# A change to a kernel

A Trainium2 kernel in raw Bass. Each change is traced through the code before it is run; then its result is given, and at the end why.

## The inputs

From the reference program:

~~~python
D_MODEL = 1024
BATCH = 1
SEQ = 256
DEPTH = 2
HEAD_DIM = 64
ROPE_THETA = 500000.0
ROPE_FRAC = 4
EPS = 1e-6
Q_BLOCK = 128
A_WIDTH = D_MODEL // 2
A_GROUPS = 4
A_GDIM = A_WIDTH // A_GROUPS
A_CHUNK = 128
B_HEADS = 8
B_QK_DIM = 32
B_V_DIM = 2 * B_QK_DIM
B_WIDTH = B_HEADS * B_V_DIM
C_WIDTH = D_MODEL // 2
C_KERNEL = 31
D_HEADS = 8
D_KV_GROUPS = 2
D_WIDTH = D_HEADS * HEAD_DIM
CMP_BLOCK = 32
CMP_STRIDE = 16
CMP_HIDDEN = 2 * HEAD_DIM
SLC_BLOCK = 64
SLC_TOPK = 16
WINDOW = 512
MEM_TOKENS = 256
M_HEADS = 4
M_WIDTH = M_HEADS * HEAD_DIM
MIX_WIDTH = A_WIDTH + B_WIDTH + M_WIDTH
EVEN_SPLITS = (A_WIDTH, A_WIDTH, A_WIDTH,
               2 * B_HEADS * B_QK_DIM, 2 * B_HEADS * B_QK_DIM, B_WIDTH, B_WIDTH,
               M_WIDTH, M_WIDTH)
ODD_SPLITS = (C_WIDTH, C_WIDTH, C_WIDTH,
              D_WIDTH, 6 * D_KV_GROUPS * HEAD_DIM, 3 * D_HEADS, D_WIDTH,
              M_WIDTH, M_WIDTH)
EVEN_IN = sum(EVEN_SPLITS)
ODD_IN = sum(ODD_SPLITS)
D_RNN = D_MODEL
def setup_inputs(seed=0):
    out = dict(first_inputs(seed))
    for name, value in second_inputs(seed + 1).items():
        if name != "x":
            out[name + "_2"] = value
    return out
def setup_inputs(seed=0):
    import zlib
    import numpy as np
    out = dict(_drawn_inputs(seed))
    spreads = {}
    factors = {'mem_norm': 7.841,
     'l0_a_vnorm': 4.243,
     'l0_b_qnorm': 2.963,
     'l0_b_knorm': 2.703,
     'l0_b_lk1': 2.986,
     'l0_b_lq2': 8.0,
     'l0_b_subln': 3.196,
     'l0_m_qnorm': 8.0,
     'l0_m_knorm': 8.0,
     'l1_c_conv_b': 3.689,
     'l1_c_norm': 3.106,
     'l1_d_qnorm': 7.143,
     'l1_d_knorm': 7.319,
     'l1_d_cmp_pos_k': 8.0,
     'l1_d_cmp_pos_v': 8.0,
     'l1_m_qnorm': 8.0,
     'l1_m_knorm': 8.0,
     'norm_mix_g_2': 2.896,
     'norm_ffn_g_2': 3.319,
     'lru_ba_2': 8.0,
     'lru_bx_2': 5.959,
     'kv_ada_b_2': 6.417,
     'kv_norm_g_2': 8.0,
     'mla_kv_latent_g_2': 8.0,
     'mla_q_latent_g_2': 8.0,
     'final_g_2': 2.812}
    for name, (base, spread) in spreads.items():
        noise = np.random.default_rng([zlib.crc32(name.encode()), seed]).standard_normal(out[name].shape)
        drawn = base * np.exp(spread * noise) if base else spread * noise
        out[name] = __import__('jax').numpy.asarray(drawn.astype(out[name].dtype))
    for name, factor in factors.items():
        out[name] = (out[name] * factor).astype(out[name].dtype)
    return out
~~~

## The kernel

This version passes the check below. Parts that the changes do not touch are left out, as marked.

~~~python
import math
from contextlib import ExitStack
import numpy as np
import concourse.bass as bass
# ... lines 5 to 10 stand in the diff
ACT = mybir.ActivationFunctionType
AX = mybir.AxisListType
P = 128
S = 256
NT = S // P
D = 1024
KD = D // P
EPS = 1e-6
NEG = -1e30
TINY = 1.1754944e-38
B_HEADS, B_DK, B_DV = 8, 32, 64
M_HEADS, HD = 4, 64
D_HEADS, D_GROUPS = 8, 2
A_GROUPS = 4
C_KERNEL, C_BLOCKS = 31, 4
CMP_BLOCK, CMP_STRIDE = 32, 16
N_CMP = (S - CMP_BLOCK) // CMP_STRIDE + 1
MIX = 1280
KMIX = MIX // P
LAM_INIT = 0.8 - 0.6 * math.exp(-0.3)
ROPE_THETA, ROPE_THETA_2 = 500000.0, 10000.0
EVEN_IN, ODD_IN = 4096, 3864
CONV_WIDTH, LRU_HEADS = 4, 4
MLA_HEADS, QK_NOPE, QK_ROPE, V_HEAD = 16, 64, 32, 64
QK = QK_NOPE + QK_ROPE
Q_LORA, KV_LORA = 384, 256
PEER_HEADS, N_KEYS, TOPK = 8, 128, 16
SLOTS = PEER_HEADS * TOPK
TWO_PI = 2.0 * math.pi
EVEN_RANGES = [(0, 1024, "gelu_tanh"), (1024, 1536, "silu"), (1536, 3072, "copy"), (3072, 3584, "silu"),
               (3584, 3840, "copy"), (3840, 4096, "silu")]
ODD_RANGES = [(0, 512, "copy"), (512, 1024, "sigmoid"), (1024, 1536, "silu"), (1536, 2816, "copy"),
              (2816, 2840, "sigmoid"), (2840, 3352, "silu"), (3352, 3608, "copy"), (3608, 3864, "silu")]
FUNCS = {"gelu_tanh": ACT.Gelu_apprx_tanh, "silu": ACT.Silu, "sigmoid": ACT.Sigmoid, "copy": ACT.Copy}
VECTORS = [("mem_norm", 8), ("l0_norm", 8), ("l1_norm", 8), ("l0_a_bs", 4), ("l1_c_conv_w", 124),
           ("l1_c_conv_b", 4), ("norm_mix_g_2", 16), ("norm_ffn_g_2", 16), ("kv_norm_g_2", 8),
           ("lru_conv_w_2", 32), ("lru_conv_b_2", 8), ("lru_ba_2", 8), ("lru_bx_2", 8),
           ("lru_lambda_2", 8), ("c_2", 8),
           ("ada_b_2", 96), ("kv_ada_b_2", 16)]
def rope_constants():
    pos = np.arange(S, dtype=np.float32)
    end = (np.arange(N_CMP) * CMP_STRIDE + CMP_BLOCK - 1).astype(np.float32)
    out = {}
    for name, p, half in (("rope4", pos, 4), ("rope8", pos, 8), ("ropec", end, 8)):
        inv = (np.float32(ROPE_THETA) ** (-np.arange(half, dtype=np.float32) / half)).astype(np.float32)
        ang = (p[:, None] * inv[None, :]).astype(np.float32)
        out[name] = np.concatenate([np.cos(ang), np.sin(ang)], axis=1).astype(np.float32)
    half = QK_ROPE // 2
    out["freqs"] = (np.float32(ROPE_THETA_2) ** (-np.arange(half, dtype=np.float32) / half)).astype(np.float32)
    return out
class Ordered:
    def __init__(self, own, counts):
        self.own, self.counts, self.eng = own, counts, None
    def on(self, eng):
        self.eng = eng
        return self
    def __call__(self, ins, sem=None, wait=True):
        sem = self.own if sem is None else sem
        ins.then_inc(sem, 1)
        n = self.counts.get(sem.num, 0) + 1
        self.counts[sem.num] = n
        if wait:
            self.eng.wait_ge(sem, n)
        return n
def build(nc, I, out, upto=99):
    ctx = ExitStack()
    counts = {}
    lasting = lambda name: ctx.enter_context(nc.semaphore(name))
    of_stage, cleared = [], []
    def sem(name):
        of_stage.append(nc.alloc_semaphore(name))
        return of_stage[-1]
    class StageBlock:
        def __enter__(self):
            self.block = nc.Block()
            return self.block.__enter__()
        def __exit__(self, *exc):
            self.block.__exit__(*exc)
            for s in cleared:
                nc.release_semaphore(s)
# ... lines 91 to 108 left out
    ident = place("ident", [P, P])
# ... lines 110 to 151 left out
    banks = [nc.alloc_psum_tensor(f"bank{i}", [P, 512], F32) for i in range(8)]
# ... lines 153 to 216 left out
    def acc_bank(g):
        return banks[g % 4]
# ... lines 219 to 242 left out
    class Modulation:
# ... lines 244 to 275 left out
        def turn(self, pe, upto_step):
            while (self.turned + 1) * KD <= upto_step:
# ... lines 278 to 281 left out
                for j in range(4):
                    last = nc.tensor.transpose(banks[4 + n % 2][:, j * P:(j + 1) * P],
                                               mod_acc[:, n % 2, j * P:(j + 1) * P], ident[:, :])
                last.then_inc(mod_turned, 1)
                self.turned += 1
        def reduce(self, f, dve, upto_step):
            while (self.reduced + 1) * KD <= upto_step:
                n = self.reduced
                dve.wait_ge(mod_turned, n + 1)
                f(nc.vector.tensor_reduce(MOD[:, 4 * n:4 * n + 4], banks[4 + n % 2][:, :].rearrange("p (a b) -> p a b", a=4),
# ... lines 292 to 308 left out
        before = lambda j: m0 + sum(plan[:max(j, 0)])
# ... lines 310 to 502 left out
    def norm_transpose(src, dst, jobs, width=D):
# ... lines 504 to 512 left out
        with StageBlock() as block:
            @block.scalar
            def _(act):
# ... lines 516 to 523 left out
                for k in range(1, K, 2):
                    act.wait_ge(tr_done, k + 1)
                    got = banks[4 + k % 4][:, 0:S]
# ... lines 527 to 534 left out
            def _(dve):
# ... lines 536 to 541 left out
                for k in range(0, K, 2):
                    dve.wait_ge(tr_done, k + 1)
                    got = banks[4 + k % 4][:, 0:S]
# ... lines 545 to 552 left out
            def _(pe):
                pe.wait_ge(xn_dve, 1)
                pe.wait_ge(xn_act, 1)
                for k in range(K):
# ... lines 557 to 559 left out
                    for t in range(NT):
                        last = nc.tensor.transpose(banks[4 + k % 4][:, t * P:(t + 1) * P],
                                                   xn[:, t, k * P:(k + 1) * P], ident[:, :])
                    last.then_inc(tr_done, 1)
        zone.at = mark
    def transpose_all(pieces, loads=()):
# ... lines 566 to 571 left out
        with StageBlock() as block:
# ... lines 573 to 576 left out
            def _(pe):
                if loads:
                    pe.wait_ge(small_loaded, v0)
                for i, (dst, src) in enumerate(pieces):
# ... lines 581 to 584 left out
                    nc.tensor.transpose(banks[i % 8][0:c, 0:r], src, ident[0:r, 0:r]).then_inc(tr_done, 1)
            def body(eng, who, get):
                f = get.on(eng)
                for i, (dst, src) in enumerate(pieces):
# ... lines 589 to 592 left out
                    if who == "a":
                        ins = nc.scalar.activation(dst, banks[i % 8][0:c, 0:r], ACT.Copy)
                    else:
                        ins = nc.vector.tensor_copy(dst, banks[i % 8][0:c, 0:r])
# ... lines 597 to 628 left out
                d = todo[i - 2][3]
                means = ss[0:p, 0, at[i - 2]]
                eng.wait_ge(dve_order, summed_last[i - 2])
                last = i - 2 == len(todo) - 1
                f(nc.vector.tensor_scalar(means, means, 1.0 / d, EPS, ALU.mult, ALU.add), mean_done if last else None,
                  wait=last)
        eng.wait_ge(dve_order, counts[dve_order.num])
        inverse_root(f, ss[0:p, 0, 0:c], ss[0:p, 1, 0:c], ss[0:p, 2, 0:c], mean_done, root_done, eng)
        scaled = None
        for i in range(len(todo) + 1):
            now = None
            if i < len(todo):
                src, dst, _, d = todo[i]
                G = src.shape[1]
                now = f(nc.vector.tensor_tensor(dst, src, ss[0:p, 1, at[i]].unsqueeze(2).broadcast_to([p, G, d]), ALU.mult),
                        wait=False)
            if i >= 1:
                src, dst, gain, d = todo[i - 1]
                G = src.shape[1]
                if len(gain.shape) == 2:
                    gain = gain[0:p].unsqueeze(1).broadcast_to([p, G, d])
                eng.wait_ge(dve_order, scaled)
                f(nc.vector.tensor_tensor(dst, dst, gain, ALU.mult), wait=i == len(todo))
            scaled = now
    def group_roots(f, eng, ss, todo, mean_done, root_done):
        p, c = todo[0][0].shape[0], sum(src.shape[1] for src, _, _, _ in todo)
        eng.wait_ge(mean_done, 1)
        f(nc.scalar.activation(ss[0:p, 1, 0:c], ss[0:p, 0, 0:c], ACT.Sqrt), root_done)
    def ropes(f, eng, todo, half, tmp):
        before = None
        room = tmp.shape[1] // 2
        used = [0, 0]
        for i in range(len(todo) + 1):
            now = None
            if i < len(todo):
                x, cos, sin = todo[i]
                p, G, _ = x.shape
                assert 4 * G * half <= room
                c = cos.unsqueeze(1).broadcast_to([p, G, half])
                s = sin.unsqueeze(1).broadcast_to([p, G, half])
                o = (i % 2) * room
                v = [tmp[0:p, o + a * G * half:o + (a + 1) * G * half].rearrange("p (g h) -> p g h", h=half) for a in range(4)]
                x1, x2 = x[:, :, 0:half], x[:, :, half:2 * half]
                if i >= 2:
                    eng.wait_ge(dve_order, used[i % 2])
                for out, a, b in ((v[0], x1, c), (v[1], x2, s), (v[2], x1, s), (v[3], x2, c)):
                    products = f(nc.vector.tensor_tensor(out, a, b, ALU.mult), wait=False)
                now = (x1, x2, v, products)
            if before is not None:
                x1, x2, v, products = before
                eng.wait_ge(dve_order, products)
                f(nc.vector.tensor_tensor(x1, v[0], v[1], ALU.subtract), wait=False)
                used[(i - 1) % 2] = f(nc.vector.tensor_tensor(x2, v[2], v[3], ALU.add), wait=i == len(todo))
            before = now
    def attention(units):
        if not stage():
            return
        mark = zone.at
        n = Stage.count
        room = HT[:, :, :]
        s_sb, p_sb = ([room[:, 4 * x + y, :] for y in range(4)] for x in range(2))
        s_bank = [banks[x] for x in (0, 1, 6, 7)]
        pt_sb = [zone("probs_t", [P, NT, P]) for _ in range(2)]
        st = zone("softmax_stats", [P, 8, 4])
        scored, maxed, exped, turned, pt_ready, pv_done, out_done, s_taken = (
            sem(f"att{n}_{x}") for x in ("scored", "maxed", "exped", "turned", "pt_ready", "pv_done", "out_done", "s_taken"))
        N = len(units)
        tiles = lambda u: [(k, min(P, u["nk"] - k * P)) for k in range((u["nk"] + P - 1) // P)]
        with StageBlock() as block:
            @block.tensor
            def _(pe):
                for i in range(N + 4):
                    if i < N:
                        u = units[i]
                        if i >= 4:
                            pe.wait_ge(s_taken, i - 3)
                        nc.tensor.matmul(s_bank[i % 4][:, 0:u["nk"]], u["qT"], u["kT"], start=True, stop=True)\
                            .then_inc(scored, 1)
                    if 3 <= i <= N + 2:
                        j, u = i - 3, units[i - 3]
                        pe.wait_ge(exped, j + 1)
                        if j >= 2:
                            pe.wait_ge(pt_ready, j - 1)
                        for k, m in tiles(u):
# ... lines 713 to 718 stand in the diff
                        if j >= 2:
                            pe.wait_ge(out_done, j - 1)
                        tl = tiles(u)
                        for k, m in tl:
                            last = nc.tensor.matmul(banks[4 + j % 2][:, 0:u["v"][0].shape[1]], pt_sb[j % 2][0:m, k, :],
                                                    u["v"][k], start=(k == 0), stop=(k == len(tl) - 1))
                        last.then_inc(pv_done, 1)
            @block.scalar
            def _(act):
                f = act_f.on(act)
                for i in range(N + 1):
                    if i < N:
                        u = units[i]
                        act.wait_ge(maxed, i + 1)
                        if i >= 4:
                            act.wait_ge(turned, i - 3)
                        f(nc.scalar.activation(p_sb[i % 4][:, 0:u["nk"]], s_sb[i % 4][:, 0:u["nk"]], ACT.Exp,
                                               bias=st[:, i % 8, 0:1], accum_out=st[:, i % 8, 1:2]), exped, wait=False)
                    if i >= 1:
                        j, u = i - 1, units[i - 1]
                        act.wait_ge(turned, j + 1)
                        if j >= 2:
                            act.wait_ge(pv_done, j - 1)
                        m = min(P, u["nk"])
                        w = len(tiles(u)) * P
                        f(nc.scalar.activation(pt_sb[j % 2][0:m, :, :].rearrange("p a b -> p (a b)")[:, 0:w],
                                               banks[2 + j % 2][0:m, 0:w], ACT.Copy), pt_ready, wait=False)
            @block.vector
            def _(dve):
                f = dve_f.on(dve)
                inverted = {}
                for i in range(N + 5):
                    if i < N:
                        u = units[i]
                        nk = u["nk"]
                        s = s_sb[i % 4][:, 0:nk]
                        dve.wait_ge(scored, i + 1)
                        if i >= 4:
                            dve.wait_ge(exped, i - 3)
                        if u["mask"] is None:
                            ins = nc.vector.tensor_scalar(s, s_bank[i % 4][:, 0:nk], u["scale"], None, ALU.mult)
                        else:
                            ins = nc.vector.scalar_tensor_tensor(s, s_bank[i % 4][:, 0:nk], u["scale"], u["mask"],
                                                                 ALU.mult, ALU.add)
                        f(ins, s_taken, wait=False)
                    if 1 <= i <= N:
                        m, u = i - 1, units[i - 1]
                        dve.wait_ge(s_taken, m + 1)
                        ins = nc.vector.tensor_reduce(st[:, m % 8, 0:1], s_sb[m % 4][:, 0:u["nk"]], AX.X, ALU.max, negate=True)
                        if u["guard"]:
                            low = f(ins, wait=False)
                        else:
                            f(ins, maxed, wait=False)
                    if i >= 3 and i - 3 < N:
                        r, u = i - 3, units[i - 3]
                        dve.wait_ge(exped, r + 1)
                        total, inv = st[:, r % 8, 1:2], st[:, r % 8, 2:3]
                        if u["guard"]:
                            f(nc.vector.tensor_scalar(total, total, TINY, None, ALU.max))
                        new_inverse = f(nc.vector.reciprocal(inv, total), wait=False)
                    else:
                        new_inverse = None
                    if 1 <= i <= N and units[i - 1]["guard"]:
                        neg_max = st[:, (i - 1) % 8, 0:1]
                        dve.wait_ge(dve_order, low)
                        f(nc.vector.tensor_scalar(neg_max, neg_max, 1e29, None, ALU.min), maxed, wait=False)
                    if i >= 4 and i - 4 < N and units[i - 4]["coef"] is not None:
                        c, u = i - 4, units[i - 4]
                        inv = st[:, c % 8, 2:3]
                        dve.wait_ge(dve_order, inverted[c])
                        inverted[c] = f(nc.vector.tensor_tensor(inv, inv, u["coef"], ALU.mult), wait=False)
                    if i >= 5:
                        j, u = i - 5, units[i - 5]
                        dve.wait_ge(dve_order, inverted[j])
                        dve.wait_ge(pv_done, j + 1)
                        inv = st[:, j % 8, 2:3]
                        bank = banks[4 + j % 2][:, 0:u["v"][0].shape[1]]
                        if u["add"]:
                            dve.wait_ge(out_done, j)
                            ins = nc.vector.scalar_tensor_tensor(u["out"], bank, inv, u["out"], ALU.mult, ALU.add)
# ... lines 799 to 856 left out
    def pool_constants(f, pool):
        f(nc.gpsimd.memset(ident[:, :], 0.0))
        f(nc.gpsimd.affine_select(out=ident[:, :], in_=ident[:, :], compare_op=ALU.not_equal, fill=1.0, base=0,
# ... lines 860 to 982 left out
    if Stage.count < upto:
# ... lines 984 to 987 left out
        def a_pe(f, pe):
            pe.wait_ge(wmask, 1)
            for t in range(NT):
                for g in range(A_GROUPS):
                    last = nc.tensor.matmul(banks[t][:, g * P:(g + 1) * P], wst[:, g, :],
                                            P0[:, t, 512 + g * P:512 + (g + 1) * P], start=True, stop=True)
                last.then_inc(z_done, 1)
        def a_dve(f, dve):
            for t in range(NT):
                dve.wait_ge(z_done, t + 1)
                for g in range(A_GROUPS):
                    c = slice(g * P, (g + 1) * P)
                    f(nc.vector.scalar_tensor_tensor(mix[:, t, c], banks[t][:, c], C("l0_a_bs", g),
# ... lines 1001 to 1088 left out
    def glu_and_conv(f, dve, j):
# ... lines 1090 to 1095 left out
        if j == TURN_AT + 1:
            for t in range(NT):
                dve.wait_ge(glu_turned, t + 1)
                f(nc.vector.tensor_copy(CT[:, :, PAD + t * P:PAD + (t + 1) * P],
                                        banks[6 + t][:, :].rearrange("p (b c) -> p b c", b=C_BLOCKS)))
# ... lines 1101 to 1113 left out
    def glu_transposes(pe, j):
        if j == TURN_AT:
            for t in range(NT):
                pe.wait_ge(glu_done, t + 1)
                for b in range(C_BLOCKS):
                    last = nc.tensor.transpose(banks[6 + t][:, b * P:(b + 1) * P], P1[:, t, b * P:(b + 1) * P], ident[:, :])
# ... lines 1120 to 1181 left out
    if Stage.count < upto:
# ... lines 1183 to 1197 left out
        def cmp_pe(f, pe):
# ... lines 1199 to 1201 left out
            for i in range(2):
                w = slots[p % 3][:, i * CMP_K * P:(i + 1) * CMP_K * P].rearrange("p (k h) -> p k h", h=P)
                pe.wait_ge(operand_ready, (i + 1) * CMP_BLOCK)
                for k in range(CMP_K):
                    last = nc.tensor.matmul(banks[4 + i][:, 0:n], w[:, k, :],
# ... lines 1207 to 1216 left out
        def cmp_act(f, act):
            for i in range(2):
                act.wait_ge(acc_ready, g0 + i + 1)
                f(nc.scalar.activation(HID[:, i, :, :].rearrange("p g n -> p (g n)"),
                                       banks[4 + i][:, 0:D_GROUPS * N_CMP], ACT.Silu), acc_free["a"], wait=False)
# ... lines 1222 to 1263 left out
    def gate_row(cols):
# ... lines 1265 to 1271 left out
        with StageBlock() as block:
            @block.vector
            def _(dve):
                f = dve_f.on(dve)
                f(nc.vector.memset(ones[:, :], 1.0))
                f(nc.vector.tensor_tensor(diag[:, :, :], ident[:, :].unsqueeze(1).broadcast_to([P, KD, P]),
                                          cols.unsqueeze(2).broadcast_to([P, KD, P]), ALU.mult), diag_ready)
                for i in range(2):
                    dve.wait_ge(row_ready, i + 1)
                    f(nc.vector.tensor_copy(GROW[:, i * 512:(i + 1) * 512], banks[i][:, :]), wait=False)
            @block.tensor
            def _(pe):
                pe.wait_ge(diag_ready, 1)
                for i in range(2):
                    nc.tensor.matmul(banks[i][:, :], ones[:, :],
# ... lines 1287 to 1397 left out
    def peer(l, q_name, gain, shift, gate_cols):
# ... lines 1399 to 1417 left out
        if stage():
# ... lines 1419 to 1425 left out
            with StageBlock() as block:
# ... lines 1427 to 1432 left out
                def _(pe):
                    for h in range(H):
# ... lines 1435 to 1443 left out
                        if h == 0:
                            pe.wait_ge(small_loaded, keys_loaded)
                            for j in range(2 * H):
                                last = nc.tensor.transpose(banks[4 + j // 4][:, (j % 4) * P:(j % 4 + 1) * P], SK[:, j, :],
                                                           ident[:, :])
# ... lines 1449 to 1455 left out
                        for i in range(2):
                            for t in range(NT):
                                c = (i * NT + t) * P
                                last = nc.tensor.matmul(banks[4 + g % 2][:, c:c + P], QT[:, g % 2, i, t * P:(t + 1) * P],
# ... lines 1460 to 1462 left out
                def _(act):
                    f = act_f.on(act)
                    nc.scalar.activation(HTH[:, :, :], HT[:, :, :], ACT.Copy).then_inc(high, 1)
                    for h in range(H):
# ... lines 1467 to 1471 left out
                        if h == 0:
                            for j in range(4):
                                act.wait_ge(keys_turned, j + 1)
                                nc.scalar.activation(SKT[:, 4 * j:4 * j + 4, :].rearrange("p a b -> p (a b)"),
                                                     banks[4 + j][:, :], ACT.Copy).then_inc(keys_t, 1)
# ... lines 1477 to 1480 left out
                        nc.scalar.activation(SC[:, g % 2, :, :, :].rearrange("p i t n -> p (i t n)"),
                                             banks[4 + g % 2][:, :], ACT.Copy).then_inc(sc_ready, 1)
# ... lines 1483 to 1621 left out
        if stage():
# ... lines 1623 to 1628 left out
            with StageBlock() as block:
# ... lines 1630 to 1652 left out
                def _(pe):
                    def step(n, s):
# ... lines 1655 to 1657 left out
                        for u in range(4):
                            last = nc.tensor.matmul(banks[s][:, u * P:(u + 1) * P], O2[:, s, u, :], O1[:, s, u, :],
# ... lines 1660 to 1667 left out
                def _(act):
# ... lines 1669 to 1674 left out
                    def store(n, s):
                        act.wait_ge(built, n + 1)
                        tok = slice(4 * n, 4 * n + 4) if type(n) is int else bass.ds(4 * n, 4)
                        nc.scalar.activation(G[:, :, tok], banks[s][:, :].rearrange("p (t e) -> p e t", t=4), ACT.Copy)\
# ... lines 1679 to 1701 left out
        if stage():
# ... lines 1703 to 1710 left out
            with StageBlock() as block:
# ... lines 1712 to 1724 left out
                def _(pe):
                    def turn(b, k, lap):
                        pe.wait_ge(u_loaded[k], 16 * lap + 16)
                        for half in range(2):
                            at_least(pe, ut_low, 2 * b - 1 + half)
                            for j in range(4):
                                c = 4 * half + j
                                last = nc.tensor.transpose(banks[half][:, j * P:(j + 1) * P],
                                                           UR[:, k, c * P:(c + 1) * P], ident[:, :])
                            last.then_inc(turned, 1)
                    def act_on(b, k):
                        at_least(pe, gelued, b - 1)
                        pe.wait_ge(ut_low, 2 * b + 2)
                        for n, (u, h) in enumerate(((UTH, HTH), (UTH, HTL), (UTL, HTH))):
                            for j in range(KD):
                                last = nc.tensor.matmul(banks[2 + k][:, 0:S], u[:, k, j, :], h[:, j, :],
                                                        start=(n + j == 0), stop=(n == 2 and j == KD - 1))
                        last.then_inc(acted, 1)
                    def apply(b, k, final):
                        pe.wait_ge(v_low, b + 1)
                        pe.wait_ge(weighted, b + 1)
                        for t in range(NT):
                            for n, (w, v) in enumerate(((WH, VH), (WH, VL), (WL, VH))):
                                for half in range(2):
                                    last = nc.tensor.matmul(banks[4 + 2 * t + half][:, :], w[:, t * P:(t + 1) * P],
# ... lines 1750 to 1753 left out
                    for i in range(4):
                        nc.tensor.matmul(banks[4 + i][:, :], WH[:, 0:P], HTH[:, 0:2, :].rearrange("p a b -> p (a b)"),
# ... lines 1756 to 1791 left out
                def _(act):
                    def split_u(b, s):
                        for half in range(2):
                            act.wait_ge(turned, 2 * b + 1 + half)
                            at_least(act, acted, b - 1)
                            nc.scalar.activation(UTH[:, s, 4 * half:4 * half + 4, :].rearrange("p a b -> p (a b)"),
                                                 banks[half][:, :], ACT.Copy).then_inc(ut_high, 1)
# ... lines 1799 to 1802 left out
                    def gelu(b, s):
                        act.wait_ge(acted, b + 1)
                        at_least(act, weighted, b - 1)
                        nc.scalar.activation(AA[:, s, :], banks[2 + s][:, 0:S], ACT.Gelu).then_inc(gelued, 1)
                    pipeline(act, split_u, split_v, gelu)
                @block.vector
                def _(dve):
# ... lines 1810 to 1812 left out
                    def split_u(b, s):
                        for half in range(2):
# ... lines 1815 to 1817 left out
                            nc.vector.tensor_tensor(UTL[:, s, c, :].rearrange("p a b -> p (a b)"), banks[half][:, :],
# ... lines 1819 to 1842 left out
        with StageBlock() as block:
# ... lines 1844 to 1848 left out
            def _(pe):
                for half in range(2):
                    pe.wait_ge(diag_ready, half + 1)
                    nc.tensor.matmul(banks[half][:, :], ones[:, :],
# ... lines 1853 to 1855 left out
            def _(act):
                for half in range(2):
                    act.wait_ge(row_ready, half + 1)
                    nc.scalar.activation(GROW[:, half * 512:(half + 1) * 512], banks[half][:, :], ACT.Copy)\
                        .then_inc(row_stored, 1)
            @block.vector
            def _(dve):
                f = dve_f.on(dve)
                f(nc.vector.memset(ones[:, :], 1.0))
                for half in range(2):
                    c = slice(4 * half, 4 * half + 4)
                    f(nc.vector.tensor_tensor(diag[:, c, :], ident[:, :].unsqueeze(1).broadcast_to([P, 4, P]),
                                              gate_cols[:, c].unsqueeze(2).broadcast_to([P, 4, P]), ALU.mult),
                      diag_ready, wait=False)
                for half in range(2):
# ... lines 1871 to 1874 left out
                    for t in range(NT):
                        f(nc.vector.tensor_tensor(gated_sum[:, t, :], banks[4 + 2 * t + half][:, :], GROW[:, c], ALU.mult),
# ... lines 1877 to 2035 left out
~~~

## The check

Each version is built for the chip and then run in the instruction-level simulator with its race detector on. The run must end, and the outputs must be finite and agree with the reference within bounds. A version can fail by a data race, a semaphore race, a deadlock, NaN or inf, wrong values, a read of memory that it has not written, or a refusal by the build. The simulator fills memory that was never written with NaN and refuses most reads of bytes that still belong to an earlier tile.

## Change 1, to the kernel above

~~~diff
--- before.py
+++ after.py
@@ -5,6 +5,7 @@
 from concourse import mybir
 F32 = mybir.dt.float32
 F32R = mybir.dt.float32r
+BF16 = mybir.dt.bfloat16
 I32 = mybir.dt.int32
 U32 = mybir.dt.uint32
 ALU = mybir.AluOpType
@@ -713,6 +714,8 @@
                             last = nc.tensor.transpose(banks[2 + j % 2][0:m, k * P:(k + 1) * P],
                                                        p_sb[j % 4][:, k * P:k * P + m], ident[:, :])
                         last.then_inc(turned, 1)
+                        filled = ident[:, :].bitcast(BF16)
+                        nc.tensor.matmul(banks[2 + j % 2][:, S:2 * S], filled[:, 0:P], filled[:, 0:2 * P], start=True, stop=True)
                     if i >= 4:
                         j, u = i - 4, units[i - 4]
                         pe.wait_ge(pt_ready, j + 1)
~~~

### Trace

1. The diff, hunk by hunk.
- Hunk 1 adds the name `BF16 = mybir.dt.bfloat16`.
- Hunk 2, in `attention`, TensorE block, after `last.then_inc(turned, 1)`: adds `filled = ident[:, :].bitcast(BF16)` and one matmul into `banks[2 + j % 2][:, S:2 * S]` with `start=True, stop=True`. It reads `ident` in SBUF, writes columns 256..511 of banks 2 and 3, and carries no increment and no wait.

2. Operand legality. `ident` is `[P, P]`, used as the identity of fp32 transposes; `place` is left out. As fp32 it has 512 bytes per partition, so the bf16 view is [128, 256]. `filled[:, 0:P]` is a 128×128 stationary operand, and `filled[:, 0:2 * P]` a moving operand of 256 columns. The output is fp32 [128, 256], bytes 1024..2047 of one bank. Shapes agree and the output stays inside one 2 KiB bank.

3. Is the source written and finite? `pool_constants` runs `nc.gpsimd.memset(ident[:, :], 0.0)` and then `affine_select` with `fill=1.0`. The word 0x3F800000 reads as the bf16 pair 0.0 and 1.0, so all products are finite. The transposes just before, on the same engine, already read `ident`, so its writer is ordered.

4. Does the write hit bytes that are read? The transposes write `banks[2 + j % 2][0:m, k * P:(k + 1) * P]`. ScalarE reads `banks[2 + j % 2][0:m, 0:w]` with `w = len(tiles(u)) * P`. `pt_sb` is `[P, NT, P]`, so `w` is at most 256. The filler's columns 256..511 are disjoint from both by address.

5. Does `start=True` harm an accumulation? The Trainium skill, "PSUM — Partial Sum Buffer", states that the first-matmul flag clears the written-bits of the bank, not the data. Banks 2 and 3 hold only transposes in this stage. The accumulating groups are in `banks[4 + j % 2]` and open with `start=(k == 0)`. The transposed data survives.

6. Neighbours on TensorE. The order in trip i is: score matmul i, transposes of j = i − 3 with `turned` on the last one, the filler, then the value matmuls of j = i − 4 behind `pe.wait_ge(pt_ready, j + 1)`. The increment of `turned` sits on the transpose before the filler. The filler therefore starts at or after the moment ScalarE is released.

7. Does anything order the filler against ScalarE's copy of the same bank?
- i = 3, j = 0, bank 2: `pe.wait_ge(exped, 1)`, transposes, `turned` = 1, then the filler writes bank 2, partitions 0..127. ScalarE at its i = 1 passes `act.wait_ge(turned, 1)` and reads `banks[2][0:m, 0:w]`. With j = 0 it has no `pv_done` wait. TensorE has not waited on `pt_ready` at all before the filler; its first such wait, `pt_ready >= 1`, comes in trip i = 4, after the filler.
- i = 4, j = 1, bank 3: `turned` = 2, the filler writes bank 3, ScalarE copies bank 3 after `turned >= 2` alone. Same gap.
- Middle, j = 5, bank 3 (for N above 5): TensorE waits `pt_ready >= 4`, which covers the copy of unit 3 only. ScalarE waits `turned >= 6` and `pv_done >= 4`. `pv_done` = 4 comes from unit 3's matmuls in trip i = 7, issued before filler 5 in trip i = 8. Neither wait covers the filler.
- Last, i = N + 2, j = N − 1: ScalarE waits `turned >= N` and `pv_done >= N − 2`, the latter raised in trip N + 1. Open again.
The filler writes all four quadrants, and the copy reads partitions 0..m−1, so quadrant 0 is shared for any m. The same skill page states that two engines on one bank and quadrant at once collide even on disjoint columns, and that colliding readers mostly get wrong data. The pair is unordered in every trip.

8. Remaining places. The next transposes into the same bank (j + 2) follow the filler on TensorE, and the Trainium skill, "TensorE: Matmul & The Clock Gate", states that matmuls start and end in program order. The last filler precedes the matmul that raises the final `pv_done`, so its end is covered. No semaphore count changes, so no wait becomes unsatisfiable. The callers of `attention` and the `stage()` test are left out.

9. Weighing. The operands are legal by shape, the values are finite and the bytes disjoint. The one fault found is step 7: a TensorE write to bank 2 or 3 with no order against ScalarE's read of that bank. It is present from j = 0 of the first attention stage, whatever the timing. The check names a PSUM bank conflict among its data races, so the run is expected to fail there, at the filler into bank 2 against the copy of `banks[2][0:m, 0:w]`.

Verdict before the run: it fails with a data race (chance of passing: 10 in 100).

### Result

The version failed with a data race.

~~~text
PsumBankConflict: PSUM bank conflict (core 0): Activation READ(bank2) and the earlier PE WRITE(bank2) both use PSUM bank 2, partitions 0-31, and nothing orders them: the earlier instruction is PE instruction #593 and engine Activation is only synchronized with PE instructions through #592.
Prior Instruction I-2434 :  PE Matmult out=[dt.float32@bank2_set+256:[[512, 128], [1, 256]]] in=[dt.bfloat16@ident_52_set:[[256, 128], [1, 256]], dt.bfloat16@ident_52_set:[[256, 128], [1, 128]]] start_tensor_calc=True stop_tensor_calc=True tile_size=(128, 128) tile_position=(0, 0) 
Current Instruction I-2835 : ACT Activation wait:S[att15_turned]>=1 out=[dt.float32@probs_t_32_2422_set:[[256, 128], [1, 128]]] in=[dt.float32@bank2_set:[[512, 128], [1, 128]], 0, 1, 0] func=ActivationFunctionType.Copy  update:S[att15_pt_ready]++1
~~~

## Trying a fix

Step 7 found it: filler j = 0 is the message's PE #593, writing bank 2 from column 256, while ScalarE's copy waits `att15_turned` >= 1, which covers PE only through #592. The filler must precede the increment of `turned`, yet follow the `pt_ready` wait, so it belongs before the transposes.

~~~diff
--- before.py
+++ after.py
@@ -711,10 +711,10 @@
                         if j >= 2:
                             pe.wait_ge(pt_ready, j - 1)
+                        filled = ident[:, :].bitcast(BF16)
+                        nc.tensor.matmul(banks[2 + j % 2][:, S:2 * S], filled[:, 0:P], filled[:, 0:2 * P], start=True, stop=True)
                         for k, m in tiles(u):
                             last = nc.tensor.transpose(banks[2 + j % 2][0:m, k * P:(k + 1) * P],
                                                        p_sb[j % 4][:, k * P:k * P + m], ident[:, :])
                         last.then_inc(turned, 1)
-                        filled = ident[:, :].bitcast(BF16)
-                        nc.tensor.matmul(banks[2 + j % 2][:, S:2 * S], filled[:, 0:P], filled[:, 0:2 * P], start=True, stop=True)
                     if i >= 4:
                         j, u = i - 4, units[i - 4]
~~~

The copy of unit j now waits for a transpose issued after filler j, so the filler has ended. For j >= 2 the filler follows `pt_ready >= j - 1`, so the copy of unit j - 2 has left the bank. No count or wait changes, and the transposes rewrite their own columns after the flag clear. The small remaining risk is a left-out use of bank 2 or 3 that reaches into the stage. Chance of passing: 94 in 100.

The patched version passed the check.

The run confirms that the build accepts the reordered lines and that the check finds no other fault; the patched version was not run on a chip. The patch cures the fault and keeps the filler, but each `turned` release now comes after a filler as well. The cause says "The filler must precede the increment of `turned`"; moving that increment from the last transpose onto the filler would also order the copy after it.

## Why change 1 failed

The deciding rule comes from the Trainium skill, "PSUM — Partial Sum Buffer": two engines must be ordered per bank and quadrant, not per address. Before the change, no TensorE write to that bank stood between the increment of `turned` and the copy. A chip would be harmed wherever the two overlap: that page reports status 1004 and mostly wrong data for the reader (not run on a chip).

The trace in hindsight. Step 7 decided it, and its counts for j = 5 (`pt_ready >= 4`, `turned >= 6`, `pv_done >= 4`) and for j = N − 1 hold. A statement in step 6 and one in step 9 do not hold, and neither changes the verdict. Step 6 says the filler starts at or after ScalarE's release, but `turned` rises when the transpose completes, and the next matmul may already be streaming by then; what matters is that nothing waits for the filler's end. Step 9 says the check names a PSUM bank conflict among its data races, but the printed check lists only a data race; the result is what shows that the conflict counts as one.

Step 2 assumed an fp32 `ident`, with `place` left out. The message settles it: the bf16 view has rows of 256. Step 3 inferred the order of `ident`'s writer from the transposes, with the waits behind it left out, and step 8 left open the callers of `attention`. The patched version keeps the same matmul, so the build accepts its operands.

To carry over. When, within one stage, a matmul is added into unused columns of a PSUM bank, in a quadrant that another engine reads, check that it sits after the wait for that bank's previous reader in the stage, if there is one, and that the increment which releases the next reader is on it, on a later matmul or transpose, or on or behind a drain after it. Disjoint columns give no protection within one bank and quadrant.
